# A change to a kernel

A Trainium2 kernel in raw Bass. Each change is traced through the code before it is run; then its result is given, and at the end why.

## The inputs

From the reference program:

~~~python
D_MODEL = 1024
BATCH = 1
SEQ = 1024
DEPTH = 1
DEC_BATCH = 8
DEC_SEQ = 4
PAST_LEN = 1024
PAGE_SIZE = 128
D_MIX = D_MODEL
D_A = D_MIX // 2
A_GROUPS = 8
A_GDIM = D_A // A_GROUPS
CHUNK = 128
D_B = D_MIX - D_A
NSA_HEADS = 8
HEAD_DIM = D_B // NSA_HEADS
NSA_KV_HEADS = 2
HPG = NSA_HEADS // NSA_KV_HEADS
KV_DIM = NSA_KV_HEADS * HEAD_DIM
CMP_LEN = 32
CMP_STRIDE = 16
CMP_HID = 2 * HEAD_DIM
SEL_BLOCK = 64
SEL_TOP = 16
WINDOW = 512
QBLOCK = 128
REL_BUCKETS = 32
REL_MAX_DIST = 128
MEM_LEN = 256
XA_HEADS = 4
XA_HEAD_DIM = D_MODEL // XA_HEADS
D_FF = 2816
CONV_W = 3
D_IN = 2 * D_A + D_B + 6 * KV_DIM + 3 * NSA_HEADS
NORM_EPS = 1e-6
NEG_INF = -1e30
FORCE_BONUS = 1e4
kernel_name = 'nsa_gmlp_hybrid_step'
~~~

The reference program's inputs, by name, type and shape:

~~~text
x_prompt: float32 [1, 1024, 1024]
x_sample: float32 [8, 4, 1024]
mem_prompt: float32 [1, 256, 1024]
cache_cmp_k: float32 [1, 80, 128, 2, 64]
cache_cmp_v: float32 [1, 80, 128, 2, 64]
cache_sel_k: float32 [1, 80, 128, 2, 64]
cache_sel_v: float32 [1, 80, 128, 2, 64]
cache_win_k: float32 [1, 8, 512, 2, 64]
cache_win_v: float32 [1, 8, 512, 2, 64]
cache_mem_k: float32 [1, 8, 256, 4, 256]
cache_mem_v: float32 [1, 8, 256, 4, 256]
state_conv: float32 [1, 8, 2, 2816]
page_table: int32 [8, 8]
g_mix: float32 [1, 1024]
w_in: float32 [1, 1024, 2328]
w_s: float32 [1, 8, 128, 128]
b_s: float32 [1, 8, 128]
ln_v_g: float32 [1, 512]
ln_v_b: float32 [1, 512]
w_cmp1_k: float32 [1, 32, 64, 128]
b_cmp1_k: float32 [1, 128]
w_cmp2_k: float32 [1, 128, 64]
b_cmp2_k: float32 [1, 64]
pe_cmp_k: float32 [1, 32, 64]
w_cmp1_v: float32 [1, 32, 64, 128]
b_cmp1_v: float32 [1, 128]
w_cmp2_v: float32 [1, 128, 64]
b_cmp2_v: float32 [1, 64]
pe_cmp_v: float32 [1, 32, 64]
rel_bias: float32 [32, 8]
g_a: float32 [1, 512]
g_b: float32 [1, 512]
w_o: float32 [1, 1024, 1024]
g_xa: float32 [1, 1024]
g_mem: float32 [1, 1024]
w_xq: float32 [1, 1024, 1024]
w_mk: float32 [1, 1024, 1024]
w_mv: float32 [1, 1024, 1024]
w_xo: float32 [1, 1024, 1024]
g_ffn: float32 [1, 1024]
w_up: float32 [1, 1024, 2816]
w_gate: float32 [1, 1024, 2816]
conv_w: float32 [1, 3, 2816]
conv_b: float32 [1, 2816]
w_down: float32 [1, 2816, 1024]
g_final: float32 [1024]
~~~

## The kernel

This version passes the check below. Parts that the changes do not touch are left out, as marked.

~~~python
import math
from contextlib import ExitStack
import numpy as np
import concourse.bass as bass
from concourse import mybir
F32 = mybir.dt.float32
F32R = mybir.dt.float32r
I32 = mybir.dt.int32
ALU = mybir.AluOpType
ACT = mybir.ActivationFunctionType
AX = mybir.AxisListType
P = 128
# ... lines 13 to 40 left out
O_HT = 0
O_W = O_HT + KD * T
BIG = O_W + KD * TMW
# ... lines 44 to 51 left out
class Chain:
    def __init__(self, eng, sem):
        self.eng, self.sem, self.n = eng, sem, 0
    def __call__(self, ins):
        self.n += 1
        ins.then_inc(self.sem, 1)
        self.eng.wait_ge(self.sem, self.n)
def norm_phase(nc, K, tag, tiles, width, gain, dst, loads=None, extra=None, arrived=None):
    parts = D // width
    n, GROUP = len(tiles), 3
    S = K.sem
# ... lines 63 to 67 left out
    with nc.Block() as block:
# ... lines 69 to 80 left out
        def _(act):
            act.wait_ge(stat_zero, 1)
            for i, (src, rows, _) in enumerate(tiles):
# ... lines 84 to 90 left out
                if i + 1 == n or (i + 1) % GROUP == 0:
                    a, b = i // GROUP * GROUP * parts, (i + 1) * parts
                    act.wait_ge(squares, b)
                    nc.scalar.activation(std[:, a:b], ss[:, a:b], ACT.Sqrt, bias=K.eps[:, 0:1],
# ... lines 95 to 98 left out
        def _(dve):
            nc.vector.memset(ss, 1.0).then_inc(stat_zero, 1)
            def scale(i):
# ... lines 102 to 109 left out
                for q in range(parts):
                    last = nc.vector.tensor_scalar(xn[:rows, i % 2, q * width:(q + 1) * width],
                                                   src[:, q * width:(q + 1) * width],
                                                   rs[:rows, i * parts + q:i * parts + q + 1], None, ALU.mult)
                last.then_inc(scaled, 1)
            def take(i):
                _, rows, col = tiles[i]
                for b in range(2):
                    dve.wait_ge(turned, 2 * i + b + 1)
                    src = K.bank[2 * (i % 2) + b][:, :].rearrange("p (k n) -> p k n", k=4)[:, :, 0:rows]
                    nc.vector.tensor_tensor(dst[:, 4 * b:4 * b + 4, col:col + rows], src,
                                            gain[:, 4 * b:4 * b + 4].unsqueeze(2).to_broadcast([P, 4, rows]),
                                            ALU.mult).then_inc(taken, 1)
# ... lines 123 to 143 left out
def x_tiles(K):
    return [(K.X[:rows_of(t), t, :], rows_of(t), t * P) for t in range(TILES)]
def x_loads(K, I):
    return [(K.X[:rows_of(t), t, :], I["x_prompt"][t] if t < TILES - 1 else I["x_sample"]) for t in range(TILES)]
# ... lines 148 to 155 left out
def feature_major(nc, K, weights, chunks, src, cols, dst, extra=None):
    S = K.sem
# ... lines 158 to 160 left out
    K.fm_taken = taken
    pieces = [(a, min(a + FREE3, cols)) for a in range(0, cols, FREE3)]
    with nc.Block() as block:
# ... lines 164 to 186 left out
        def _(act):
            for u in range(2):
                act.sem_inc(taken[u], 1)
# ... lines 190 to 203 left out
def project_norm(nc, K, tag, weights, src, gain, dst, scratch, before=None, sync=None, split=None, x_came=None):
    S = K.sem
# ... lines 206 to 217 left out
    with nc.Block() as block:
# ... lines 219 to 257 left out
        def _(act):
# ... lines 259 to 268 left out
            def root(r, a, b, width, ready):
                act.wait_ge(squares, count[0])
                nc.scalar.activation(std[:r, a:b], ss[:r, a:b], ACT.Sqrt, bias=K.eps[:r, 0:1], scale=1.0 / width).then_inc(ready, 1)
# ... lines 272 to 281 left out
            for t in range(n):
# ... lines 283 to 286 left out
                square_sum(K.X[:r, t, :], r, 2 * n + t)
# ... lines 288 to 305 left out
        def _(dve):
            link = Chain(dve, link_sem)
            def scale1(t):
# ... lines 309 to 311 left out
                for q in range(2):
                    last = nc.vector.tensor_scalar(xn1[:r, t % 2, q * DA:(q + 1) * DA], x[:, q * DA:(q + 1) * DA],
                                                   rs[:r, 2 * t + q:2 * t + q + 1], None, ALU.mult)
                last.then_inc(scaled1, 1)
            def take(t, bank, g, turned, taken, to):
                r = rows_of(t)
                for b in range(2):
                    dve.wait_ge(turned, 2 * t + b + 1)
                    nc.vector.tensor_tensor(to[:, 4 * b:4 * b + 4, :], K.bank[bank + b][:, :].rearrange("p (k n) -> p k n", k=4)[:, :, 0:r],
                                            g[:, 4 * b:4 * b + 4].unsqueeze(2).to_broadcast([P, 4, r]), ALU.mult).then_inc(taken, 1)
# ... lines 322 to 338 left out
            for t in range(n):
                r = rows_of(t)
                for h in range(2):
                    x = K.X[:r, t, h * 512:(h + 1) * 512]
                    dve.wait_ge(done, 2 * t + h + 1)
                    nc.vector.tensor_tensor(x, K.bank[2 * (t % 2) + h][:r, :], x, ALU.add).then_inc(added, 1)
# ... lines 345 to 351 left out
                nc.vector.tensor_scalar(xn2[:r, :], K.X[:r, t, :], rs[:r, 2 * n + t:2 * n + t + 1], None, ALU.mult).then_inc(scaled2, 1)
# ... lines 353 to 358 left out
def gather(sp, K, half, name, first=0, count=NS // 2):
# ... lines 360 to 373 left out
def gating_operands(K, I):
# ... lines 375 to 378 left out
    return [(tmp[:, 0:DA], I["ln_v_g"].to_broadcast([P, DA])), (tmp[:, DA:2 * DA], I["ln_v_b"].to_broadcast([P, DA])),
            (ws, I["ws_t"]), (wss[:SROWS], I["ws_s"]), (cp[:, 768:776], I["bs_t"]), (cp[:SROWS, 776:784], I["bs_s"]),
            (cp[:, 784:912], I["causal"]), (cp[:SROWS, 912:944], I["causal_s"]), (cp[:, 990:991], I["cmp_valid"])]
def gating_phase(nc, K, I, O):
    S = K.sem
# ... lines 384 to 398 left out
    with nc.Block() as block:
# ... lines 400 to 436 left out
                    for k in range(KD):
                        last = nc.tensor.matmul(K.bank[3 * (t % 2) + s][:r, 0:b - a],
                                                K.HT[:, k, t * P:t * P + r], w[:, k, a:b],
                                                start=k == 0, stop=k == KD - 1)
                last.then_inc(p_done, 1)
                if t >= 2 and t % 2 == 0:
                    gate(t // 2 - 1)
            gate(TILES // 2)
        @block.scalar
        def _(act):
            link = Chain(act, a_chain)
            for t in range(TILES):
                r = rows_of(t)
                bank = 3 * (t % 2)
                act.wait_ge(p_done, t + 1)
                nc.scalar.activation(K.M[:r, t, 0:DA], K.bank[bank][:r, :], ACT.Gelu_apprx_tanh).then_inc(uv_taken, 1)
                nc.scalar.activation(K.M[:r, t, DA:D], K.bank[bank + 1][:r, :], ACT.Gelu_apprx_tanh,
                                     accum_out=sv[:r, t:t + 1]).then_inc(uv_taken, 1)
                act.wait_ge(uv_taken, 2 * (t + 1))
                link(nc.scalar.activation(nm[:r, t:t + 1], sv[:r, t:t + 1], ACT.Copy, scale=-1.0 / DA))
                link(nc.scalar.activation(junk[:r, :], K.M[:r, t, DA:D], ACT.Square, bias=nm[:r, t:t + 1],
                                          accum_out=sq[:r, t:t + 1]))
                nc.scalar.activation(sd[:r, t:t + 1], sq[:r, t:t + 1], ACT.Sqrt, bias=K.eps[:r, 0:1],
                                     scale=1.0 / DA).then_inc(sd_ready, 1)
            act.wait_ge(rest_taken, 2 * TILES)
            nc.scalar.activation(K.GT[:, 0:8, :], K.GT[:, 0:8, :], ACT.Sigmoid).then_inc(sig, 1)
            nc.scalar.activation(K.GT[:SROWS, 8, :], K.GT[:SROWS, 8, :], ACT.Sigmoid).then_inc(sig, 1)
        @block.vector
        def _(dve):
            link = Chain(dve, v_chain)
            dve.wait_ge(gd, 16 * len(gating_operands(K, I)))
            nc.vector.tensor_tensor(ws, ws, caus.unsqueeze(1).to_broadcast([P, AG, P]), ALU.mult).then_inc(masked, 1)
            nc.vector.tensor_tensor(wss[:SROWS], wss[:SROWS], causs[:SROWS].unsqueeze(1).to_broadcast([SROWS, AG, SROWS]),
                                    ALU.mult).then_inc(masked, 1)
            def gated(pair):
                t = 2 * pair
                m = min(2, TILES - t)
                r = rows_of(t)
                b = bs if r == P else bss
                dve.wait_ge(mixed, pair + 1)
                for g in range(AG):
                    u = K.M[:r, t:t + m, g * AGD:(g + 1) * AGD]
                    mix = K.ps[:r, 3072 + g * 128:3072 + g * 128 + m * AGD].rearrange("p (m d) -> p m d", m=m)
                    last = nc.vector.scalar_tensor_tensor(u, mix, b[:r, g:g + 1], u, ALU.add, ALU.mult)
                last.then_inc(mixed_used, 1)
            for t in range(TILES):
                r = rows_of(t)
                bank = K.bank[3 * (t % 2) + 2]
                v = K.M[:r, t, DA:D]
                dve.wait_ge(p_done, t + 1)
                nc.vector.tensor_copy(K.VT[:r, t, :], bank[:r, 0:2 * KV]).then_inc(rest_taken, 1)
                nc.vector.tensor_copy(K.GT[:r, t, :], bank[:r, 2 * KV:2 * KV + 3 * H]).then_inc(rest_taken, 1)
                dve.wait_ge(sd_ready, t + 1)
                link(nc.vector.reciprocal(rsd[:r, t:t + 1], sd[:r, t:t + 1]))
                link(nc.vector.tensor_scalar(v, v, nm[:r, t:t + 1], rsd[:r, t:t + 1], ALU.add, ALU.mult))
                link(nc.vector.tensor_tensor(v, v, lng[:r, :], ALU.mult))
                nc.vector.tensor_tensor(v, v, lnb[:r, :], ALU.add).then_inc(v_ready, 1)
                if t >= 2 and t % 2 == 0:
                    gated(t // 2 - 1)
            gated(TILES // 2)
            dve.wait_ge(sig, 1)
            gt = K.GT[:, 0:8, :].rearrange("p t (h b) -> p h t b", b=3)
            for b in range(3):
                last = nc.vector.tensor_copy(K.GS[:, :, :, b], gt[:, :, :, b])
            link(last)
            link(nc.vector.tensor_scalar(K.GS[:, :, 0, 0], K.GS[:, :, 0, 0], valid, None, ALU.mult))
CMP_OPERANDS = 7
def compress_operands(sp, K, I):
    w2, pe_t, b1, b2k, b2v, _ = K.cmp_small
    for to, of in [(w2[v], I["w_cmp2"][v]) for v in range(2)] + [(pe_t[v], I["pe_cmp"][v]) for v in range(2)] + \
                  [(b1, I["b_cmp1"]), (b2k, I["b2k"]), (b2v, I["b2v"].to_broadcast([P, P]))]:
        sp.dma_start(to, of).then_inc(K.cmp_came, 16)
def compress_phase(nc, K, I):
    S = K.sem
    ar = K.big[:, O_HT:BIG]
    pages = [K.slots[half][:, v].rearrange("p (g t) -> p g t", g=2) for half in range(2) for v in range(2)]
    w1 = K.cmp_w1
    dein = [ar[:, 12288 + 1024 * v:12288 + 1024 * (v + 1)].rearrange("p (r t) -> p r t", r=2) for v in range(2)]
    own = [ar[:, 14336 + 1024 * v:14336 + 1024 * (v + 1)].rearrange("p (g t) -> p g t", g=2) for v in range(2)]
    hid = [ar[:, 16384 + 512 * u:16384 + 512 * (u + 1)] for u in range(2)]
# ... lines 517 to 523 stand in the diff
        def _(sp):
            sp.wait_ge(dei, 2)
            for v in range(2):
                for g in range(2):
                    for r in range(2):
                        sp.dma_start(own[v][64 * r:64 * r + 64, g, :], dein[v][64 * g:64 * g + 64, r, :]).then_inc(came_own, 16)
            gather(sp, K, 1, "cmp")
            sample_windows(sp, K, I, 0)
            sp.wait_ge(first, 2)
            gather(sp, K, 0, "sel")
        @block.vector
        def _(dve):
# ... lines 536 to 544 stand in the diff
                if v == 0 and half is None:
                    last = nc.vector.tensor_scalar(K.KCP[:, :], bank[:, 0:NCMP], b2k, None, ALU.add)
                elif v == 0:
                    last = nc.vector.tensor_scalar(K.KCS[:, 4 * half:4 * half + 4, :],
                                                   bank[:, 0:4 * NCMP].rearrange("p (n c) -> p n c", n=4), b2k, None, ALU.add)
                elif half is None:
                    last = nc.vector.tensor_tensor(K.VCP[:NCMP, :], bank[:NCMP, 0:P], b2v[:NCMP, :], ALU.add)
                else:
                    last = nc.vector.tensor_tensor(K.VCS[:NCMP, 4 * half:4 * half + 4, :],
                                                   bank[:NCMP, :].rearrange("p (n c) -> p n c", n=4),
                                                   b2v[:NCMP, :].unsqueeze(1).to_broadcast([NCMP, 4, P]), ALU.add)
                last.then_inc(out, 1)
# ... lines 557 to 564 stand in the diff
                    act.wait_ge(second, n - 1)
                nc.scalar.activation(hid[n % 2][:, 0:m], K.bank[n % 2][:, 0:m], ACT.Gelu_apprx_tanh,
                                     bias=hb[:, v:v + 1]).then_inc(hidden, 1)
                if n == 3:
                    act.wait_ge(came_own, 128)
                    sample_operands(act, K, I)
# ... lines 571 to 583 stand in the diff
                    pe.wait_ge(came_own, 128)
                    src, m = own[v], 2 * NCMP
                else:
                    pe.wait_ge(K.slots_came[half], SLOT_PAGES)
                    src, m = pages[2 * half + v], 8 * NCMP
                if n >= 2:
                    pe.wait_ge(hidden, n - 1)
                for q in range(16):
                    if half is None:
                        rhs = src[:, :, q:q + 8 * NCMP - 7:8]
                    else:
                        rhs = src.rearrange("p g (n t) -> p g n t", n=4)[:, :, :, q:q + 8 * NCMP - 7:8]
                    last = nc.tensor.matmul(K.bank[n % 2][:, 0:m], w1[v][:, q, :], rhs, start=q == 0, stop=q == 15)
                last.then_inc(first, 1)
            def rows(n):
                v, half = rounds[n]
                pe.wait_ge(hidden, n + 1)
                if n >= 2:
                    pe.wait_ge(out, n - 1)
                seqs = 1 if half is None else 4
                bank = K.bank[2 + n % 2]
                for g in range(2):
                    if v == 0:
                        last = nc.tensor.matmul(bank[64 * g:64 * g + 64, 0:seqs * NCMP], w2[0],
                                                hid[n % 2][:, g * seqs * NCMP:(g + 1) * seqs * NCMP], start=True, stop=True)
                    else:
                        for s in range(seqs):
                            at = (g * seqs + s) * NCMP
# ... lines 612 to 622 stand in the diff
def sample_windows(sp, K, I, half):
    kw, vw = K.windows[half]
    sp.dma_start(kw, I["win_kt"][4 * half:4 * half + 4].rearrange("n p t -> p n t")).then_inc(K.windows_came[half], 16)
    for n in range(4):
        sp.dma_start(vw[:, n].rearrange("p (b c) -> p b c", b=4),
                     I["win_v"][4 * half + n].rearrange("(b p) c -> p b c", p=P)).then_inc(K.windows_came[half], 16)
SAMPLE_OPERANDS = 7 + 4 + NS
def sample_outputs(sp, K, half, of):
    for n in range(4):
        for g in range(2):
            to = bass.AP(K.o_dram.tensor, (half * 4 + n) * TS * DA + g * 256, [[HD, HPG], [DA, TS], [1, HD]])
            sp.dma_start(to, of[32 * n + 16 * g:32 * n + 16 * g + 16, 64 * g:64 * g + 64]).then_inc(K.sample_out, 16)
def sample_operands(sp, K, I):
    dq, gm, mn, ovl, mw, t4, gr, jj = K.sample_small
    for to, of in [(K.big[:, O_HT + 12288:O_HT + 12288 + I["oh_s"].shape[1]], I["oh_s"]), (dq, I["dq"]), (gm, I["gmat"]),
                   (mn, I["mask_new"]), (mw, I["mask_win"]), (ovl[:NCMP], I["overlap"]), (jj, I["jidx"])] + \
                  [(t4[32 * q:32 * q + 32, :], I["rel_bias"]) for q in range(4)]:
        sp.dma_start(to, of).then_inc(K.sample_came, 16)
    for half in range(2):
        for n in range(4):
            of = bass.AP(K.gates_dram.tensor, (half * 4 + n) * TS * 3 * H, [[3, H], [3 * H, TS], [1, 3]])
            sp.dma_start(gr[32 * n:32 * n + 32, half, :], of).then_inc(K.sample_came, 16)
def sample_attention(nc, K, I):
    S = K.sem
    ar = K.big[:, O_HT:BIG]
    SC = ar[:, 12288:12288 + 1664]
    SB = ar[:, 13952:13952 + 1664]
    PT = ar[:, 15616:15616 + 15 * P].rearrange("p (b n) -> p b n", b=15)
    a = 15616 + 15 * P
    tabq, (dq, gm, mn, ovl, mw, t4, gr, jj) = ar[:, a:a + 128], K.sample_small
    qbd = ar[:, a + 512:a + 768].rearrange("p (n r) -> p n r", n=NS)
    OS = K.sample_o
    imp, eq = ar[:, a + 940:a + 957], ar[:, a + 960:a + 974]
    st = ar[:, a + 990:a + 1010]
    PC = ar[:, a + 1020:a + 1020 + 63]
    assert a + 1083 <= BIG - O_HT - P
    c_sel, c_new, c_win, c_cmp, c_end = 0, 1024, 1088, 1600, 1663
    oh = SC
    came_c, zeroed, prep = K.sample_came, S("sa_zeroed"), S("sa_prep")
    pb, bias_done, scores, taken = S("sa_bias_product"), S("sa_bias"), S("sa_scores"), S("sa_scores_taken")
    vch, ach, impt, impu, nmr, exps = S("sa_dve"), S("sa_act"), S("sa_pe_imp"), S("sa_imp_taken"), S("sa_max"), S("sa_exp")
    pready, turned, ptaken, pv, otaken = S("sa_probs"), S("sa_turned"), S("sa_pt"), S("sa_pv"), S("sa_o")
    blocks = [(i * P, P) for i in range(8)] + [(c_new, 32), (c_new + 32, 32)] + \
             [(c_win + i * P, P) for i in range(4)] + [(c_cmp, NCMP)]
    with nc.Block() as block:
        @block.sync
        def _(sp):
            gather(sp, K, 1, "sel")
            sp.wait_ge(otaken, 1)
            sample_outputs(sp, K, 0, OS)
        @block.gpsimd
        def _(pool):
            nc.gpsimd.memset(qbd, 0.0).then_inc(zeroed, 1)
        @block.tensor
        def _(pe):
            pe.wait_ge(prep, 1)
            for i, (x, y) in enumerate([(0, 512), (512, 1024), (1024, 1536), (1536, c_end)]):
                last = nc.tensor.matmul(K.bank[i][:, 0:y - x], tabq, oh[:, x:y], start=True, stop=True)
            last.then_inc(pb, 1)
            pe.wait_ge(bias_done, 1)
            pe.wait_ge(prep, 3)
            def score(half):
                KS, VS = K.slots[half][:, 0], K.slots[half][:, 1]
                KW, VW = K.windows[half]
                pe.wait_ge(K.slots_came[half], 2 * SLOT_PAGES)
                pe.wait_ge(K.windows_came[half], 80)
                for n in range(4):
                    s = 4 * half + n
                    rows = slice(32 * n, 32 * n + 32)
                    for i in range(2):
                        nc.tensor.matmul(K.bank[i][rows, :], qbd[:, s, :], KS[:, n * 1024 + 512 * i:n * 1024 + 512 * i + 512], start=True, stop=True)
                    nc.tensor.matmul(K.bank[2][rows, 0:32], qbd[:, s, :], K.FM[:, 6, SEQ:T], start=True, stop=True)
                    nc.tensor.matmul(K.bank[2][rows, 32:64], qbd[:, s, :], K.FM[:, 7, SEQ:T], start=True, stop=True)
                    nc.tensor.matmul(K.bank[3][rows, :], qbd[:, s, :], KW[:, n], start=True, stop=True)
                    last = nc.tensor.matmul(K.bank[2][rows, 64:64 + NCMP], qbd[:, s, :], K.KCS[:, s, :], start=True, stop=True)
                last.then_inc(scores, 1)
            score(0)
            for half in range(2):
                VS, VW = K.slots[half][:, 1], K.windows[half][1]
                pe.wait_ge(impu, 3 * half + 1)
# ... lines 703 to 732 left out
        def _(dve):
            link = Chain(dve, vch)
            dve.wait_ge(came_c, 16 * SAMPLE_OPERANDS)
            nc.vector.tensor_tensor(tabq.rearrange("p (n h q) -> p n h q", n=4, h=H),
                                    t4.unsqueeze(1).unsqueeze(3).to_broadcast([P, 4, H, 4]),
                                    dq.rearrange("p (n h q) -> p n h q", n=4, h=H), ALU.mult).then_inc(prep, 1)
            dve.wait_ge(zeroed, 1)
            for g in range(2):
                nc.vector.tensor_scalar(qbd[64 * g:64 * g + 64, :, 16 * g:16 * g + 16].rearrange("p n (h q) -> p n h q", h=4),
                                        K.FM[64 * g:64 * g + 64, 0:4, SEQ:T].rearrange("p h (n q) -> p n h q", n=NS),
                                        HD ** -0.5, None, ALU.mult).then_inc(prep, 1)
# ... lines 744 to 747 left out
            link(nc.vector.tensor_tensor(SB[:, c_win:c_win + 4], SB[:, c_win:c_win + 4], mw, ALU.add))
            dve.sem_inc(bias_done, 1)
# ... lines 750 to 754 left out
            for half in range(2):
# ... lines 756 to 758 left out
                nc.vector.tensor_tensor(SC[:, c_cmp:c_end], K.bank[2][:, 64:64 + NCMP], SB[:, c_cmp:c_end], ALU.add)
                nc.vector.tensor_tensor(SC[:, 0:512], K.bank[0][:, :], SB[:, 0:512], ALU.add)
                nc.vector.tensor_tensor(SC[:, 512:1024], K.bank[1][:, :], SB[:, 512:1024], ALU.add)
                nc.vector.tensor_tensor(SC[:, c_win:c_win + 512], K.bank[3][:, :], SB[:, c_win:c_win + 512], ALU.add)
                link(nc.vector.tensor_tensor(SC[:, c_new:c_new + 64], K.bank[2][:, 0:64], SB[:, c_new:c_new + 64], ALU.add))
                link(nc.vector.tensor_tensor(SC[:, c_new:c_new + 64], SC[:, c_new:c_new + 64], mn[:, half, :], ALU.add))
                link(nc.vector.tensor_reduce(st[:, 0:1], SC[:, c_cmp:c_end], AX.X, ALU.max, negate=True))
                dve.sem_inc(nmr, 1)
                dve.wait_ge(exps, 3 * half + 1)
                link(nc.vector.reciprocal(st[:, 4:5], st[:, 3:4]))
                link(nc.vector.tensor_scalar(PC, SC[:, c_cmp:c_end], st[:, 4:5], None, ALU.mult))
                dve.sem_inc(impu, 1)
# ... lines 771 to 774 left out
                dve.sem_inc(impu, 1)
                dve.wait_ge(impt, 3 * half + 2)
                link(nc.vector.tensor_copy(imp, K.bank[4][:, 128:128 + NSEL]))
                dve.sem_inc(impu, 1)
                dve.wait_ge(impt, 3 * half + 3)
                cand = K.bank[4][:, 161:175]
                link(nc.vector.tensor_reduce(st[:, 5:6], cand, AX.X, ALU.min))
                link(nc.vector.scalar_tensor_tensor(eq, cand, st[:, 5:6], jj, ALU.is_equal, ALU.mult))
                link(nc.vector.tensor_reduce(st[:, 6:7], eq, AX.X, ALU.max))
                link(nc.vector.tensor_scalar(eq, jj, st[:, 6:7], NEG, ALU.is_equal, ALU.mult))
                part = SC[:, SELB:15 * SELB].rearrange("p (b k) -> p b k", b=14)
                link(nc.vector.tensor_tensor(part, part, eq.unsqueeze(2).to_broadcast([P, 14, SELB]), ALU.add))
                nc.vector.tensor_reduce(st[:, 1:2], SC[:, 0:c_new + 32], AX.X, ALU.max, negate=True)
                link(nc.vector.tensor_reduce(st[:, 2:3], SC[:, c_new + 32:c_cmp], AX.X, ALU.max, negate=True))
                dve.sem_inc(nmr, 1)
# ... lines 790 to 793 left out
                link(nc.vector.tensor_tensor(st[:, 14:17], st[:, 14:17], gr[:, half, :], ALU.mult))
                nc.vector.tensor_scalar(SC[:, 0:c_new + 32], SC[:, 0:c_new + 32], st[:, 15:16], None, ALU.mult)
                nc.vector.tensor_scalar(SC[:, c_new + 32:c_cmp], SC[:, c_new + 32:c_cmp], st[:, 16:17], None, ALU.mult)
                nc.vector.tensor_scalar(SC[:, c_cmp:c_end], SC[:, c_cmp:c_end], st[:, 14:15], None, ALU.mult).then_inc(pready, 1)
# ... lines 798 to 810 left out
        def _(act):
            sample_windows(act, K, I, 1)
            for half in range(2):
                act.wait_ge(nmr, 2 * half + 1)
                nc.scalar.activation(SC[:, c_cmp:c_end], SC[:, c_cmp:c_end], ACT.Exp, bias=st[:, 0:1],
                                     accum_out=st[:, 3:4]).then_inc(exps, 1)
                act.wait_ge(nmr, 2 * half + 2)
                nc.scalar.activation(SC[:, 0:c_new + 32], SC[:, 0:c_new + 32], ACT.Exp, bias=st[:, 1:2],
                                     accum_out=st[:, 11:12]).then_inc(exps, 1)
                nc.scalar.activation(SC[:, c_new + 32:c_cmp], SC[:, c_new + 32:c_cmp], ACT.Exp, bias=st[:, 2:3],
                                     accum_out=st[:, 12:13]).then_inc(exps, 1)
def prompt_attention(nc, K, I):
    S = K.sem
    ar = K.big[:, O_HT:BIG]
    strips = [ar[:, 2560 * g:2560 * (g + 1)] for g in range(2)]
    qz = [ar[:, 5120 + 1024 * g:5120 + 1024 * (g + 1)] for g in range(2)]
    sc = [ar[:, 7168 + 1728 * b:7168 + 1728 * (b + 1)] for b in range(2)]
    pt = [ar[:, 10624 + 1792 * b:10624 + 1792 * (b + 1)].rearrange("p (b n) -> p b n", b=14) for b in range(2)]
    gh = [ar[:, 14208 + 24 * g:14208 + 24 * (g + 1)].rearrange("p (t b) -> p t b", b=3) for g in range(2)]
    sta = [ar[:, 14300 + 16 * b:14300 + 16 * (b + 1)] for b in range(2)]
# ... lines 831 to 834 left out
    probs, pv, o_taken, vch = S("pa_probs"), S("pa_pv"), S("pa_o_taken"), S("pa_dve")
# ... lines 836 to 853 left out
    with nc.Block() as block:
# ... lines 855 to 876 left out
        def _(pe):
            pe.sem_inc(pv, 2)
# ... lines 879 to 894 left out
            def turn(j, u, group):
                b, cnt, bl, _ = group
                pe.wait_ge(t_taken[b], j * per[b] + cnt)
                if bl[0][1] < P:
                    pe.sem_inc(steps[1], 1)
# ... lines 900 to 928 left out
        def _(dve):
            dve.sem_inc(s_taken, 1)
            count = [0]
            def link(ins, j):
                count[0] += 1
                ins.then_inc(vch, 1)
                dve.wait_ge(vch, j * CHAIN + count[0])
            def add_bias(j, u):
# ... lines 937 to 942 left out
                dve.sem_inc(steps[0], 1)
# ... lines 944 to 946 left out
                nc.vector.tensor_tensor_reduce(out=s[:, 0:w], in0=K.ps4[:, 0:w], in1=strips[g][:, 895 + w:895:-1], scale=1.0,
                                               scalar=-3e38, op0=ALU.add, op1=ALU.max, accum_out=mx[:, 1:2])
                nc.vector.tensor_tensor_reduce(out=s[:, 1024:1024 + ww], in0=K.ps4[:, 1024:1024 + ww],
                                               in1=strips[g][:, STRS + ww - 1:STRS - 1:-1], scale=1.0,
                                               scalar=-3e38, op0=ALU.add, op1=ALU.max, accum_out=mx[:, 2:3])
                nc.vector.tensor_tensor_reduce(out=s[:, 1664:1664 + NCMP], in0=K.ps4[:, 1664:1664 + NCMP],
                                               in1=strips[g][:, at:at - 16 * NCMP + 15:-16] if i else strips[g][:, at::-16], scale=1.0,
                                               scalar=-3e38, op0=ALU.add, op1=ALU.max, accum_out=mx[:, 0:1]).then_inc(s_taken, 1)
                dve.wait_ge(s_taken, j * U + u + 2)
                nc.vector.tensor_scalar(mx[:, 4:7], mx[:, 0:3], -1.0, None, ALU.mult).then_inc(negmax, 1)
            def gate(j, u):
# ... lines 958 to 963 left out
                link(nc.vector.tensor_tensor(m[:, 12:15], m[:, 12:15], gh[g][:, i, :], ALU.mult), j)
                nc.vector.tensor_scalar(s[:, 0:w], s[:, 0:w], m[:, 13:14], None, ALU.mult)
                nc.vector.tensor_scalar(s[:, 1024:1024 + ww], s[:, 1024:1024 + ww], m[:, 14:15], None, ALU.mult)
                nc.vector.tensor_scalar(s[:, 1664:1664 + NCMP], s[:, 1664:1664 + NCMP], m[:, 12:13], None, ALU.mult).then_inc(probs, 1)
            with dve.Fori(0, 4) as j:
                count[0] = 0
                for g in range(2):
                    src = K.FM[64 * g:64 * g + 64, bass.ds(j, 1), 0:SEQ].rearrange("p a n -> p (a n)")
                    nc.vector.tensor_scalar(qz[g][64 * g:64 * g + 64, :], src, HD ** -0.5, None, ALU.mult).then_inc(q_ready[g], 1)
# ... lines 973 to 979 left out
        def _(act):
            for b in range(TB):
                act.sem_inc(t_taken[b], 1)
            act.sem_inc(o_taken, 1)
            def exp(j, u):
# ... lines 985 to 989 left out
                for b, x, y in ((1, 0, w), (2, 1024, 1024 + ww), (0, 1664, 1664 + NCMP)):
                    nc.scalar.activation(s[:, x:y], s[:, x:y], ACT.Exp, bias=m[:, 4 + b:5 + b],
# ... lines 992 to 1012 left out
def bias_rows(nc, K, I, fm):
    S = K.sem
# ... lines 1015 to 1048 left out
def memory_values(nc, K, I, O, memt, mkt, mv, weights, following):
    S = K.sem
# ... lines 1051 to 1075 left out
class CrossSample:
    def __init__(self, K):
        S = K.sem
# ... lines 1079 to 1095 left out
def cross_prompt(nc, K, I, qx, mkt, mv, sample):
    S = K.sem
# ... lines 1098 to 1103 left out
    turned, taken, pv, o_taken, vch = S("xp_turned"), S("xp_turned_taken"), S("xp_pv"), S("xp_o_taken"), S("xp_dve")
    with nc.Block() as block:
# ... lines 1106 to 1149 left out
        def _(dve):
            link = Chain(dve, vch)
            def maxima(t):
# ... lines 1153 to 1155 left out
                link(nc.vector.tensor_reduce(m[:, 0:4], K.ps[:, b * 512:(b + 2) * 512].rearrange("p (h m) -> p h m", h=XH),
                                             AX.X, ALU.max))
                nc.vector.tensor_scalar(m[:, 4:8], m[:, 0:4], -(XHD ** -0.5), None, ALU.mult).then_inc(neg, 1)
# ... lines 1159 to 1163 left out
            for t in range(n):
# ... lines 1165 to 1167 left out
                nc.vector.tensor_tensor(px[t % 2], px[t % 2], m[:, 12:16].unsqueeze(2).to_broadcast([P, XH, MEM]),
                                        ALU.mult).then_inc(probs, 1)
# ... lines 1170 to 1178 left out
        def _(act):
            def exp(t):
# ... lines 1181 to 1184 left out
                for h in range(XH):
                    nc.scalar.activation(px[t % 2][:, h, :], K.bank[2 * (t % 2) + h // 2][:, (h % 2) * MEM:(h % 2 + 1) * MEM],
                                         ACT.Exp, bias=m[:, 4 + h:5 + h], scale=XHD ** -0.5,
# ... lines 1188 to 1196 left out
def cross_sample(nc, K, I, sample, weights):
    S = K.sem
# ... lines 1199 to 1202 left out
    pv, o_taken, o_turned, o_done, vch = S("xs_pv"), S("xs_o_taken"), S("xs_o_turned"), S("xs_o_done"), S("xs_dve")
    with nc.Block() as block:
# ... lines 1205 to 1246 left out
        def _(dve):
            link = Chain(dve, vch)
            for half in range(2):
                dve.wait_ge(k_used, 4 * half + 4)
                link(nc.vector.tensor_reduce(st[:, 0:1], K.bank[0][:, 0:MEM], AX.X, ALU.max))
                nc.vector.tensor_scalar(st[:, 1:2], st[:, 0:1], -(XHD ** -0.5), None, ALU.mult).then_inc(neg, 1)
                dve.wait_ge(exps, half + 1)
                link(nc.vector.reciprocal(st[:, 3:4], st[:, 2:3]))
                nc.vector.tensor_scalar(px, px, st[:, 3:4], None, ALU.mult).then_inc(probs, 1)
# ... lines 1256 to 1265 left out
        def _(act):
            for half in range(2):
# ... lines 1268 to 1270 left out
                nc.scalar.activation(px, K.bank[0][:, 0:MEM], ACT.Exp, bias=st[:, 1:2], scale=XHD ** -0.5,
# ... lines 1272 to 1274 left out
def ffn(nc, K, I, O, mem, high, low, landing, w_came):
    S = K.sem
# ... lines 1277 to 1291 left out
    conv_done, gelu_done, vch = S("ff_conv_done"), S("ff_gelu"), S("ff_dve")
# ... lines 1293 to 1304 left out
    with nc.Block() as block:
        @block.sync
        def _(sp):
            sp.dma_start(prev, I["conv_prev"]).then_inc(small, 16)
            sp.dma_start(cwb, I["conv_wb"]).then_inc(small, 16)
            sp.dma_start(g[:, :], I["g_final"].to_broadcast([P, D])).then_inc(gain_came, 16)
# ... lines 1311 to 1327 left out
            for t in range(TILES):
                sp.wait_ge(y, t + 1)
                to = O["y_prompt"][t] if t < TILES - 1 else O["y_sample"]
                sp.dma_start(to, K.X[:rows_of(t), t, :]).then_inc(K.out_sem, 16)
# ... lines 1332 to 1405 left out
        def _(act):
# ... lines 1407 to 1450 left out
            for t in range(TILES):
# ... lines 1452 to 1455 left out
                nc.scalar.activation(square[:r, :], K.X[:r, t, :], ACT.Square, accum_out=ss[:r, t:t + 1]).then_inc(squares, 1)
                act.wait_ge(squares, t + 1)
                nc.scalar.activation(std[:r, t:t + 1], ss[:r, t:t + 1], ACT.Sqrt, bias=K.eps[:r, 0:1], scale=1.0 / D).then_inc(std_ready, 1)
        @block.vector
        def _(dve):
            dve.sem_inc(down_taken, 2)
            dve.wait_ge(small, 32)
            dve.wait_ge(zeroed, 2)
            def chunk(p, e):
                n = 0
                def link(ins):
                    nonlocal n
                    n += 1
                    ins.then_inc(vch, 1)
                    dve.wait_ge(vch, at(p, e, LINKS, n))
# ... lines 1471 to 1479 left out
                nc.vector.tensor_scalar(ct[:, 0:SEQ], ext[:, 0:SEQ], w[0], w[3], ALU.mult, ALU.add)
                link(nc.vector.tensor_scalar(cs, es[:, :, 0:4], w[0], w[3], ALU.mult, ALU.add))
                nc.vector.scalar_tensor_tensor(ct[:, 0:SEQ], ext[:, 1:SEQ + 1], w[1], ct[:, 0:SEQ], ALU.mult, ALU.add)
                link(nc.vector.scalar_tensor_tensor(cs, es[:, :, 1:5], w[1], cs, ALU.mult, ALU.add))
                nc.vector.tensor_copy(co[:, c, 0:2].rearrange("p a n -> p (a n)"), ext[:, SEQ:SEQ + 2])
                link(nc.vector.tensor_copy(co[:, c, 2:18].rearrange("p a (n q) -> p (a n) q", q=2), es[:, :, 4:6]))
                nc.vector.scalar_tensor_tensor(ct[:, 0:SEQ], ext[:, 2:SEQ + 2], w[2], ct[:, 0:SEQ], ALU.mult, ALU.add)
                link(nc.vector.scalar_tensor_tensor(cs, es[:, :, 2:6], w[2], cs, ALU.mult, ALU.add))
                dve.sem_inc(conv_done, 1)
                dve.wait_ge(gelu_done, at(p, e, 1, 1))
                dve.wait_ge(gate_done, at(p, e, 1, 1))
                for x, (a, b) in enumerate(pieces):
                    last = nc.vector.tensor_tensor(ct[:, a:b], ct[:, a:b], K.bank[3 + x][:, 0:b - a], ALU.mult)
                last.then_inc(act_made, 1)
                dve.wait_ge(act_made, at(p, e, 1, 1))
                dve.sem_inc(gate_taken, 1)
            def add(p, q, t):
                x = K.X[:rows_of(t), t, q * 256:(q + 1) * 256]
                n = q * TILES + t
                dve.wait_ge(down_done, p * PRODUCTS + (n + 1))
                if q == 0 and t == 0:
                    dve.wait_ge(down_taken, p * PRODUCTS + 2)
                nc.vector.tensor_tensor(x, K.bank[6 + n % 2][:rows_of(t), 0:256], x, ALU.add).then_inc(down_taken, 1)
            def norm(t):
                r = rows_of(t)
                dve.wait_ge(std_ready, t + 1)
                nc.vector.reciprocal(rs[:r, t:t + 1], std[:r, t:t + 1]).then_inc(rs_ready, 1)
                dve.wait_ge(rs_ready, t + 1)
                nc.vector.scalar_tensor_tensor(K.X[:r, t, :], K.X[:r, t, :], rs[:r, t:t + 1], g[:r, :], ALU.mult, ALU.mult).then_inc(y, 1)
            chunk(0, 0)
            with dve.Fori(0, loops) as p:
                for e in range(1, GRP + 1):
                    chunk(p, e)
                for q in range(QUARTERS):
                    for t in range(TILES):
                        add(p, q, t)
            chunk(loops, 1)
            dve.wait_ge(gain_came, 16)
            for q in range(QUARTERS):
                for t in range(TILES):
                    add(loops, q, t)
                    if q == QUARTERS - 1 and t >= 1:
                        norm(t - 1)
            norm(TILES - 1)
class Places:
    def outs(self, n):
        self.n_out += n
        return self.n_out
def program(nc, I, O):
    ctx = ExitStack()
    with ctx:
        K = Places()
        K.n_out, K.page_regs = 0, None
        first_part, K.sems = ExitStack(), []
        def phase_sem(name):
            K.sems.append(first_part.enter_context(nc.semaphore(name)))
            return K.sems[-1]
        K.sem = phase_sem
        sb = lambda name, shape, dt=F32: ctx.enter_context(nc.sbuf_tensor(name, shape, dt))
        K.ident = sb("ident", [P, P])
        K.gains = sb("gains", [P, 5, KD])
        K.GT = sb("gates_by_token", [P, TILES, 3 * H])
        K.GS = sb("gates_by_head", [P, H, TILES - 1, 3])
        K.stat = sb("stat", [P, 3, 3 * TILES])
        K.eps = sb("eps", [P, 1])
        K.table = sb("table", [BUCKETS + 1, H])
        K.page_table = sb("pages", [1, NS * NPAGE], I32)
        K.n_pool = I["pool_sel"].shape[0]
        x_place, big_place, top_place = ExitStack(), ExitStack(), ExitStack()
        x = x_place.enter_context(nc.sbuf_tensor("x", [P, TILES * D], F32, side="right"))
        K.big = big_place.enter_context(nc.sbuf_tensor("big", [P, BIG], F32, side="right"))
        K.top = top_place.enter_context(nc.sbuf_tensor("top", [P, TOP], F32))
        K.tmp = K.top[:, O_TMP:O_TMP + 2 * D]
        K.ps = ctx.enter_context(nc.psum_tensor("ps", [P, 8 * 512], F32))
        K.bank = [K.ps[:, 512 * b:512 * (b + 1)] for b in range(8)]
        K.ps4 = K.ps[:, 0:2048]
        K.junk = K.ps[:, 3072:4096]
        K.X = x[:, :].rearrange("p (t n) -> p t n", t=TILES)
        K.HT = K.big[:, O_HT:O_W].rearrange("p (k n) -> p k n", k=KD)
        K.M = K.top[:, O_M:O_FM].rearrange("p (t n) -> p t n", t=TILES)
        K.FM = K.top[:, O_FM:O_VT].rearrange("p (c n) -> p c n", c=8)
        K.VT = K.top[:, O_VT:O_TMP].rearrange("p (t n) -> p t n", t=TILES)
        cp = K.top[:, O_CP:TOP]
        K.KCP, K.VCP = cp[:, 0:63], cp[:, 64:192]
        K.KCS = cp[:, 192:696].rearrange("p (n c) -> p n c", n=NS)
        K.VCS = cp[:, 696:1720].rearrange("p (n c) -> p n c", n=NS)
        K.vec_dram = nc.dram_tensor("bias_rows", [H, VECS + VECW], F32).ap()
        K.gates_dram = nc.dram_tensor("sample_gates", [SROWS, 3 * H], F32).ap()
        K.o_dram = nc.dram_tensor("sample_out", [SROWS, DA], F32).ap()
        K.out_sem, K.gates_sem, K.wtm_sem, K.gating_sem, K.x_came = (
            ctx.enter_context(nc.semaphore(name)) for name in
            ("outputs_written", "gates_in_dram", "token_major_weights", "gating_operands", "x_came_again"))
        K.slots = [a.rearrange("p (v n) -> p v n", v=2) for a in (x[:, 0:8192], K.big[:, O_HT:O_HT + 8192])]
        K.slots_came = [K.sem(f"pages_half{i}") for i in range(2)]
# ... lines 1574 to 1580 stand in the diff
        K.cmp_w1 = [K.big[:, O_HT + 8192 + 2048 * v:O_HT + 10240 + 2048 * v].rearrange("p (q h) -> p q h", h=P) for v in range(2)]
        K.cmp_w1_came = [K.sem(f"cmp_w{v}_came") for v in range(2)]
        K.sample_came, K.sample_out, K.sample_back = (K.sem(f"sample_{n}") for n in ("operands", "out_dram", "out_back"))
        K.sample_o = K.big[:, BIG - 128:BIG]
        K.pools = {"cmp": I["pool_cmp"], "sel": I["pool_sel"]}
        K.windows = [(K.M[:, 0:4, DA:D], K.M[:, 4:8, DA:D]),
                     tuple(K.big[:, O_HT + 8192 + 2048 * i:O_HT + 10240 + 2048 * i].rearrange("p (n t) -> p n t", n=4) for i in range(2))]
        K.windows_came = [K.sem(f"windows{i}") for i in range(2)]
        const_came, eps_set = K.sem("const_came"), K.sem("eps_set")
        with nc.Block() as block:
            @block.sync
            def _(sp):
                sp.dma_start(K.ident[:, :], I["ident"]).then_inc(const_came, 16)
                sp.dma_start(K.gains[:, :, :], I["gains"]).then_inc(const_came, 16)
                sp.wait_ge(const_came, 32)
            @block.gpsimd
            def _(pool):
                nc.gpsimd.memset(K.eps[:, :], EPS).then_inc(eps_set, 1)
                pool.wait_ge(eps_set, 1)
        fm = Ring(K, "fm", I["w_fm"], K.top[:, O_FM - 2048:O_FM])
        beside, store_rows, rows_stored = bias_rows(nc, K, I, fm)
        norm_phase(nc, K, "mix", x_tiles(K), D, K.gains[:, 0, :], K.HT, x_loads(K, I), beside)
        def states(sp):
            sp.wait_ge(rows_stored, 16)
            for u in range(2):
                sp.wait_ge(K.fm_taken[u], 5)
            sp.dma_start(O["fm"].rearrange("c p n -> p c n"), K.FM[:, 4:8, :]).then_inc(K.out_sem, 16)
            for v in range(2):
                sp.dma_start(O["win_old"][v], I["win_old"][v][:, TS:WIN, :]).then_inc(K.out_sem, 16)
            K.outs(3)
        def small(sp):
            for to, of in gating_operands(K, I):
                sp.dma_start(to, of).then_inc(K.gating_sem, 16)
        feature_major(nc, K, fm, 8, K.HT, T, K.FM,
                      {"sync": states, ("sync", 0): store_rows, ("sync", 1): lambda sp: gather(sp, K, 0, "cmp", 0, 2),
                       ("sync", 2): lambda sp: gather(sp, K, 0, "cmp", 2, 2), ("sync", 5): small})
        gating_phase(nc, K, I, O)
        compress_phase(nc, K, I)
        sample_attention(nc, K, I)
        prompt_attention(nc, K, I)
        with nc.Block() as block:
            parts = [K.sems[i::5] for i in range(5)]
            @block.gpsimd
            def _(pool):
                for s in parts[0]:
                    pool.sem_clear(s)
            @block.sync
            def _(sp):
                for s in parts[1]:
                    sp.sem_clear(s)
            @block.scalar
            def _(act):
                for s in parts[2]:
                    act.sem_clear(s)
            @block.vector
            def _(dve):
                for s in parts[3]:
                    dve.sem_clear(s)
            @block.tensor
            def _(pe):
                for s in parts[4]:
                    pe.sem_clear(s)
        first_part.close()
        wo = projection_weights(K, "wo", I["w_o"])
        memx = K.top[:, O_FM + 4096:O_FM + 6144].rearrange("p (t n) -> p t n", t=2)
        mk = Ring(K, "mk", I["w_mk"], K.top[:, O_FM + 6144:O_FM + 8192])
        mem_came = [K.sem(f"memory_rows{t}") for t in range(2)]
        def weights_and_memory(sp, added):
            wo[2](sp)
            for t in range(2):
                sp.dma_start(memx[:, t, :], I["mem_prompt"][t]).then_inc(mem_came[t], 16)
            mk.load(sp)
        project_norm(nc, K, "wo", wo, K.HT, K.gains[:, 2, :], K.HT, K.top[:, O_FM:O_FM + 4 * D],
                     before=([(K.M[:rows_of(t), t, :], rows_of(t), t * P) for t in range(TILES)], K.gains[:, 1, :]),
                     sync=weights_and_memory, x_came=K.x_came)
        m = K.top[:, O_M:O_FM]
        memt = m[:, 2048:4096].rearrange("p (k n) -> p k n", k=KD)
        mkt = m[:, 4096:6144].rearrange("p (k n) -> p k n", k=KD)
        mv = m[:, 6144:8192].rearrange("p (t n) -> p t n", t=2)
        xq = Ring(K, "xq", I["w_xq"], K.top[:, O_TMP:O_TMP + 2048])
# ... lines 1661 to 1781 left out
    arrays, I, O = {}, {}, {}
# ... lines 1783 to 1785 left out
        I[n] = nc.dram_tensor(f"in_{n}", a.shape, mybir.dt.from_np(a.dtype), kind="ExternalInput").ap()
# ... lines 1787 to 1807 left out
~~~

## The check

Each version is built for the chip and then run in the instruction-level simulator with its race detector on. The run must end, and the outputs must be finite and agree with the reference within bounds. A version can fail by a data race, a semaphore race, a deadlock, NaN or inf, wrong values, a read of memory that it has not written, or a refusal by the build. The simulator fills memory that was never written with NaN and refuses most reads of bytes that still belong to an earlier tile.

## Change 1, to the kernel above

~~~diff
--- before.py
+++ after.py
@@ -517,7 +517,10 @@
     w2, pe_t, b1, b2k, b2v, hb = K.cmp_small
     came_w, came_w2, came_own, dei = K.cmp_w1_came, K.cmp_came, S("cmp_own_came"), S("cmp_split")
     first, hidden, second, out, biased = S("cmp_first"), S("cmp_hidden"), S("cmp_second"), S("cmp_out"), S("cmp_bias")
-    pe_w1 = S("cmp_pe_product")
+    pe_w1, summed, vch = S("cmp_pe_product"), S("cmp_pe_sums"), S("cmp_dve")
+    terms = ar[:, 16384:18432].rearrange("p (q h) -> p q h", h=P)
+    c = K.x_tail
+    ones, sums = c[:, 168:169], [c[:, 320 + P * v:320 + P * (v + 1)] for v in range(2)]
     rounds = [(0, 0), (1, 0), (0, None), (1, None), (0, 1), (1, 1)]
     with nc.Block() as block:
         @block.sync
@@ -536,9 +539,16 @@
             for v in range(2):
                 nc.vector.tensor_copy(dein[v][:, :, :], K.FM[:, 4 + v, 0:SEQ].rearrange("p (t r) -> p r t", r=2)).then_inc(dei, 1)
             dve.wait_ge(came_w2, 16 * CMP_OPERANDS)
+            link = Chain(dve, vch)
+            link(nc.vector.memset(ones, 1.0))
+            for v in range(2):
+                dve.wait_ge(came_w[v], 16)
+                link(nc.vector.tensor_tensor(terms, w1[v], pe_t[v].unsqueeze(2).to_broadcast([P, 16, P]), ALU.mult))
+                link(nc.vector.tensor_reduce(sums[v], terms.rearrange("p q h -> p h q"), AX.X, ALU.add))
+                dve.sem_inc(summed, 1)
             for v in range(2):
                 dve.wait_ge(pe_w1, v + 1)
-                nc.vector.tensor_tensor(hb[:, v:v + 1], K.bank[6][:, v:v + 1], b1[:, v:v + 1], ALU.add).then_inc(biased, 1)
+                nc.vector.tensor_tensor(hb[:, v:v + 1], K.bank[6 + v][:, v:v + 1], b1[:, v:v + 1], ALU.add).then_inc(biased, 1)
             for n, (v, half) in enumerate(rounds):
                 dve.wait_ge(second, n + 1)
                 bank = K.bank[2 + n % 2]
@@ -557,8 +567,8 @@
         @block.scalar
         def _(act):
             for n, (v, half) in enumerate(rounds):
-                if n <= 1:
-                    act.wait_ge(biased, v + 1)
+                if n == 0:
+                    act.wait_ge(biased, 2)
                 m = 2 * NCMP if half is None else 8 * NCMP
                 act.wait_ge(first, n + 1)
                 if n >= 2:
@@ -571,13 +581,10 @@
         @block.tensor
         def _(pe):
             pe.wait_ge(came_w2, 16 * CMP_OPERANDS)
-            def bias(v):
-                pe.wait_ge(came_w[v], 16)
-                for q in range(16):
-                    last = nc.tensor.matmul(K.bank[6][:, v:v + 1], w1[v][:, q, :], pe_t[v][:, q:q + 1],
-                                            start=q == 0, stop=q == 15)
-                last.then_inc(pe_w1, 1)
-                pe.wait_ge(biased, v + 1)
+            def bias():
+                for v in range(2):
+                    pe.wait_ge(summed, v + 1)
+                    nc.tensor.matmul(K.bank[6 + v][:, v:v + 1], sums[v], ones, start=True, stop=True).then_inc(pe_w1, 1)
             def hidden_rows(n):
                 v, half = rounds[n]
                 if half is None:
@@ -612,11 +619,12 @@
                             last = nc.tensor.matmul(bank[:NCMP, s * P + 64 * g:s * P + 64 * g + 64],
                                                     hid[n % 2][:, at:at + NCMP], w2[1], start=True, stop=True)
                 last.then_inc(second, 1)
-            bias(0)
+            for v in range(2):
+                pe.wait_ge(came_w[v], 16)
             for n in range(len(rounds)):
-                if n == 1:
-                    bias(1)
                 hidden_rows(n)
+                if n == 0:
+                    bias()
                 if n >= 1:
                     rows(n - 1)
             rows(len(rounds) - 1)
@@ -1574,7 +1582,7 @@
         t = K.top[:, O_TMP:O_TMP + 2 * D]
         K.sample_small = (t[:, 0:128], t[:, 128:256], t[:, 256:384].rearrange("p (h n) -> p h n", h=2), t[:, 384:401],
                           t[:, 402:406], t[:, 408:416], t[:, 416:422].rearrange("p (h b) -> p h b", h=2), t[:, 424:438])
-        c = x[:, 8192:9216]
+        c = K.x_tail = x[:, 8192:9216]
         K.cmp_small = ([c[:, 64 * v:64 * (v + 1)] for v in range(2)], [c[:, 128 + 16 * v:144 + 16 * v] for v in range(2)],
                        c[:, 160:162], c[:, 162:163], c[:, 192:320], c[:, 164:166])
         K.cmp_came = K.sem("compress_operands")
~~~

### Trace

1. Hunks in order.
 - Lines 517+: new semaphores `summed` and `vch`. `terms` is `ar[:, 16384:18432]` as [128,16,128]. `ones` is column 168 and `sums[v]` are columns 320:448 and 448:576 of `K.x_tail`.
 - Vector block: a memset, then per `v` a multiply, a reduce and `sem_inc(summed, 1)`. The bias add now reads `K.bank[6 + v][:, v:v + 1]`.
 - Scalar block: one wait, `biased` 2 at n == 0, instead of waits for 1 and 2.
 - Tensor block: `bias()` does two single matmuls into banks 6 and 7, and its wait on `biased` is gone.
 - Tensor order: both `came_w` waits come first, then `hidden_rows(0)`, `bias()`, `hidden_rows(1)`, `rows(0)`.
 - Program: `K.x_tail` names `x[:, 8192:9216]`.

2. Does `terms` fit in `big`? T is 1024 + 32 = 1056, so `O_W` is 8 × 1056 = 8448. Gating uses 512 + 512 + 2·128 + 24 = 1304 token-major columns per k, so BIG would be 8448 + 10432 = 18880. Independently, the passing assert `a + 1083 <= BIG - O_HT - P`, with a = 15616 + 1920 = 17536, demands BIG of at least 18747. The end, 18432, is inside either way.

3. What else lives in 16384:18432? `slots[1]` is 0:8192, `w1` is 8192:12288, `dein` is 12288:14336 and `own` is 14336:16384. All stop at or before 16384. `K.sample_o` is the last 128 columns, 18752:18880. The overlap is `hid[0]` = 16384:16896 and `hid[1]` = 16896:17408, both written by the Scalar engine. Can the GELU of round 0 write `hid[0]` while the Vector engine still reads `terms`? ACT passes `act.wait_ge(biased, 2)` first. That value needs both bias adds, which the Vector engine issues after the last `link(...tensor_reduce(sums[v]...))` has waited for its own completion. Round 1 on `hid[1]` follows on the same queue. The overlap is ordered.

4. Is `x_tail` free at 168 and 320:576? `K.cmp_small` occupies 0:128, 128:160, 160:162, 162:163, 164:166 and 192:320. Column 168 lies in the gap and 320:576 lies after the last one. `slots[0]` is x columns 0:8192, so neither the cmp gather nor `gather(sp, K, 0, "sel")` reaches 8192. The tile has 9216 columns, so 8192 + 576 is within it. Any scratch use of this region inside gating would be in left-out lines, and that block has closed before this one. The reload behind `x_came_again` is also in left-out lines. The printed sync and scalar bodies of compression and the sync body of sample attention issue none.

5. Vector chain by hand. After the two `dein` copies and the wait for 112 on `came_w2`, `memset(ones)` gives vch 1 and a wait for 1. With v=0: `came_w[0]` 16, multiply, wait 2, reduce, wait 3, `summed` 1. With v=1: `came_w[1]` 16, multiply, wait 4, reduce, wait 5, `summed` 2. The Trainium skill's Vector page says that the drain does not make a same-engine read-after-write safe. Is each such read guarded? Multiply to reduce is, through the link, and so is the second multiply overwriting `terms` after the first reduce. The bare `sem_inc` could run ahead of an engine instruction, but each one stands behind a completed wait on `vch`, so `summed` really means that the sums and `ones` are written.

6. Shapes and operands. `pe_t[v]` is [128,16]; `unsqueeze(2)` and the broadcast give [128,16,128], equal to `w1[v]` and `terms`. `pe_t` came with `came_w2`. The rearranged reduce input is [128,128,16], reduced over q into [128,128]. All operands are in SBUF, start at partition 0 and are 4-byte values, so no quadrant mismatch arises. The strided innermost read only costs time.

7. Arithmetic. The former value was sum over q and p of w1[p,q,h]·pe[p,q]. Now `sums[v][p,h]` is the sum over q, and the matmul `sums[v].T @ ones` sums over p and yields one column of 128 rows h. Same quantity, fp32 rounding aside. With v=0 it writes bank 6 column 0, and with v=1 bank 7 column 1. The add reads `K.bank[6 + v][:, v:v + 1]`, the same two places. `start=True` overwrites, so old bits in the banks do not matter.

8. The removed `pe.wait_ge(biased, v + 1)` used to keep PE out of bank 6 while the Vector engine read it. Is a collision open now? Matmul 0 goes to bank 6, `pe_w1` becomes 1, and the Vector engine reads bank 6 while matmul 1 may write bank 7. The PSUM page puts the collision at the same bank and quadrant, and these are different banks. The read of bank 7 needs `pe_w1` 2, carried by the matmul itself. PE's later work in this phase targets banks 0 to 3. Gating's mix outputs in banks 6 and 7 belong to the closed block.

9. Hidden banks. Round 0 writes bank 0 and raises `first` to 1. ACT reads it after `biased` 2 and `first` 1. Round 1 writes bank 1, a different bank. Round 2 rewrites bank 0 only after `pe.wait_ge(hidden, 1)`. At round 5 PE waits for `hidden` 4, meaning that round 3 left bank 1. `rows(5)` waits for `hidden` 6 and `out` 4. These counts are unchanged.

10. Is there a cycle? PE at start waits for `came_w2` and both `came_w`, all DMA completions. `hidden_rows(0)` waits for `slots_came[0]`; its gathers are issued during `feature_major`. `bias()` waits for `summed`, and the Vector engine reaches that without needing PE. PE raises `pe_w1` to 2, the Vector engine raises `biased` to 2, ACT runs round 0, and `hidden` 1 lets `rows(0)` start. The Vector engine then waits for `second` 1. `dei` is raised before all of this, so the sync engine's `own` copies and `came_own` 128 do not depend on the new code. At the end `rows(5)` gives `second` 6 and `out` 6. No wait closes on itself.

11. Does ACT lose a guard at n=1? Both columns of `hb` are covered by the wait for 2 at n=0. `b1` is read by the Vector engine after `came_w2`. At n=3 `sample_operands` writes `oh_s` from `big` column 12288 after `came_own` 128. By `c_end` it needs about 1663 columns, ending near 13952, away from `terms`. The small operands go to `K.top`, not `x_tail`. Who loads `w1` is in left-out lines, but every reader now waits for its 16: PE at the top of its stream and the Vector engine inside its loop.

12. Semaphores. `summed`, `pe_w1`, `biased` and `vch` each have one incrementing engine in order. The new names come through `S(...)`, so they enter `K.sems` and are cleared in the later block. Two more count against the 256 on the core, of which some are reserved; the full total cannot be formed from the printed lines, and the visible phases hold fewer.

13. Weighing. Nothing found breaks order, shape, space or value. The riskiest new access is the `terms` scratch lying over `hid[0]` and `hid[1]`, closed by `act.wait_ge(biased, 2)` behind the linked reduce. Next is PE's lost wait, closed by the move to banks 6 and 7. The forecast is that the version will pass; the remaining doubt rests on left-out lines and the semaphore total.

Verdict before the run: it passes the check (chance of passing: 91 in 100).

### Result

The version passed the check.

## Why change 1 passed

A near version failed with a data race:

~~~text
PsumBankConflict: PSUM bank conflict (core 0): DVE READ(ps) and the earlier PE WRITE(ps) both use PSUM bank 6, partitions 0-31, and nothing orders them: the earlier instruction is PE instruction #544 and engine DVE is only synchronized with PE instructions through #543.
Prior Instruction I-1667 :  PE Matmult wait:S[cmp_pe_sums]>=2 out=[dt.float32@ps_set+3073:[[4096, 128], [1, 1]]] in=[dt.float32@x_set+8360:[[9216, 128], [1, 1]], dt.float32@x_set+8640:[[9216, 128], [1, 128]]] start_tensor_calc=True stop_tensor_calc=True tile_size=(128, 128) tile_position=(0, 0)  update:S[cmp_pe_product]++1
[cut]
~~~

From that version to this one:

~~~diff
--- before.py
+++ after.py
@@ -549,5 +549,5 @@
             for v in range(2):
                 dve.wait_ge(pe_w1, v + 1)
-                nc.vector.tensor_tensor(hb[:, v:v + 1], K.bank[6][:, v:v + 1], b1[:, v:v + 1], ALU.add).then_inc(biased, 1)
+                nc.vector.tensor_tensor(hb[:, v:v + 1], K.bank[6 + v][:, v:v + 1], b1[:, v:v + 1], ALU.add).then_inc(biased, 1)
             for n, (v, half) in enumerate(rounds):
                 dve.wait_ge(second, n + 1)
@@ -585,5 +585,5 @@
                 for v in range(2):
                     pe.wait_ge(summed, v + 1)
-                    nc.tensor.matmul(K.bank[6][:, v:v + 1], sums[v], ones, start=True, stop=True).then_inc(pe_w1, 1)
+                    nc.tensor.matmul(K.bank[6 + v][:, v:v + 1], sums[v], ones, start=True, stop=True).then_inc(pe_w1, 1)
             def hidden_rows(n):
                 v, half = rounds[n]
~~~

The easiest place to break was PSUM. The removed `pe.wait_ge(biased, v + 1)` had kept PE off the bias bank until the Vector engine had read it. In `bias()` the second matmul waits only for `summed` 2, so it may run while the Vector engine, released by `pe_w1` 1, reads the first product. `K.bank[6 + v]` in both the matmul and the add keeps the two in different banks, and the read of bank 7 waits for `pe_w1` 2.

The near version had `K.bank[6]` in both lines. Its message names the pair: the write at `ps_set+3073` is column 1 of bank 6, with `wait:S[cmp_pe_sums]>=2`, so it is the v = 1 matmul, PE instruction #544. The Vector engine was synchronized only through #543, likely the v = 0 matmul. The columns differ but the bank is shared. The deciding rule, in the message and on the PSUM skill page, is that two engines must be ordered by bank and quadrant, not by address.

The scratch `terms` over `hid[0]` and `hid[1]` is held by `act.wait_ge(biased, 2)`, which follows both linked reduces.

On a chip. No chip run of this version is shown, and a pass in the simulator leaves that open.

The trace in hindsight. The forecast was right. Step 8 decided it: it asked what the removed wait on `biased` had protected and closed the question with the separate banks, exactly where the near version failed. Step 3 closed the overlap of 16384:18432 with `hid`. Recounted: `vch` ends at 5, `own` ends at 16384, `came_own` reaches 8 × 16 = 128, and `sums[1]` starts at x column 8192 + 448 = 8640, as in the message. Steps 4 and 11 leaned on left-out lines for the earlier use of `x_tail` and the loader of `w1`, and step 12 guessed at the semaphore total; the passing run settles these for the build and simulator.

To carry over. When a change removes a wait between successive matmuls whose results another engine reads, check that the next matmul writes a different PSUM bank from the one still being read; different columns of one bank are not enough.
